# A change to a kernel

A Trainium2 kernel in raw Bass. Each change is traced through the code before it is run; then its result is given, and at the end why.

## The inputs

From the reference program:

~~~python
D_MODEL = 1024
BATCH = 1
SEQ = 256
DEPTH = 2
N_MEM = 256
GLA_HEADS = 4
GLA_DK = 64
GLA_DV = 128
GLA_RANK = 16
GLA_TAU = 16.0
GLA_CHUNK = 64
NSA_HEADS = 8
NSA_GROUPS = 2
NSA_DH = 64
CMP_LEN = 32
CMP_STRIDE = 16
CMP_HIDDEN = 256
SLC_LEN = 64
N_SEL = 8
WINDOW = 512
DIFF_HEADS = 8
DIFF_DH = 64
DIFF_DV = 128
XATTN_HEADS = 4
XATTN_DH = 64
D_FF = 2816
N_EXPERTS = 8
TOP_K = 2
Q_BLOCK = 128
EPS = 1e-6
NEG = -1e30
TINY = 1e-30
FORCE_SCORE = 1e4
GLA_SIZES = [GLA_HEADS * GLA_DK, GLA_HEADS * GLA_DK, GLA_HEADS * GLA_DV, GLA_HEADS * GLA_DV, GLA_RANK]
NSA_KV = NSA_GROUPS * NSA_DH
NSA_SIZES = [NSA_HEADS * NSA_DH, NSA_KV, NSA_KV, NSA_KV, NSA_KV, NSA_KV, NSA_KV, 3 * NSA_HEADS]
P0_SIZES = GLA_SIZES + NSA_SIZES
P0 = sum(P0_SIZES)
MIX0_OUT = GLA_HEADS * GLA_DV + NSA_HEADS * NSA_DH
P1_SIZES = [DIFF_HEADS * DIFF_DH] * 4 + [DIFF_HEADS * DIFF_DV]
P1 = sum(P1_SIZES)
MIX1_OUT = DIFF_HEADS * DIFF_DV
kernel_name = 'hybrid_gla_nsa_diffattn_moe'
~~~

The reference program's inputs, by name, type and shape:

~~~text
x: float32 [1, 256, 1024]
mem: float32 [1, 256, 1024]
mix_norm_0: float32 [1024]
w_in_0: float32 [1024, 2856]
gla_w_alpha_0: float32 [16, 256]
gla_b_alpha_0: float32 [256]
gla_out_norm_0: float32 [128]
nsa_cmp_pos_k_0: float32 [32, 64]
nsa_cmp_w1_k_0: float32 [2048, 256]
nsa_cmp_w2_k_0: float32 [256, 64]
nsa_cmp_pos_v_0: float32 [32, 64]
nsa_cmp_w1_v_0: float32 [2048, 256]
nsa_cmp_w2_v_0: float32 [256, 64]
w_out_0: float32 [1024, 1024]
xattn_norm_0: float32 [1024]
xattn_mem_norm_0: float32 [1024]
xattn_wq_0: float32 [1024, 256]
xattn_wk_0: float32 [1024, 256]
xattn_wv_0: float32 [1024, 256]
xattn_wo_0: float32 [256, 1024]
ffn_norm_0: float32 [1024]
ffn_w_gate_0: float32 [1024, 2816]
ffn_w_up_0: float32 [1024, 2816]
ffn_w_down_0: float32 [2816, 1024]
mix_norm_1: float32 [1024]
w_in_1: float32 [1024, 3072]
diff_lq1_1: float32 [64]
diff_lk1_1: float32 [64]
diff_lq2_1: float32 [64]
diff_lk2_1: float32 [64]
diff_out_norm_1: float32 [128]
w_out_1: float32 [1024, 1024]
xattn_norm_1: float32 [1024]
xattn_mem_norm_1: float32 [1024]
xattn_wq_1: float32 [1024, 256]
xattn_wk_1: float32 [1024, 256]
xattn_wv_1: float32 [1024, 256]
xattn_wo_1: float32 [256, 1024]
ffn_norm_1: float32 [1024]
moe_router_1: float32 [1024, 8]
moe_w_gate_1: float32 [8, 1024, 2816]
moe_w_up_1: float32 [8, 1024, 2816]
moe_w_down_1: float32 [8, 2816, 1024]
final_norm: float32 [1024]
~~~

## The kernel

This version passes the check below. Parts that the changes do not touch are left out, as marked.

~~~python
import math
from contextlib import ExitStack
import concourse.bass as bass
from concourse import mybir
F32 = mybir.dt.float32
F32R = mybir.dt.float32r
I32 = mybir.dt.int32
U8 = mybir.dt.uint8
ALU = mybir.AluOpType
ACT = mybir.ActivationFunctionType
AX = mybir.AxisListType.X
P = 128
D = 1024
DC = D // P
TT = 2
EPS = 1e-6
# ... lines 17 to 22 left out
FU = [512] * 5 + [256]
NE = 8
CMP = 15
# ... lines 26 to 29 left out
CV = dict(mix0=0, xat0=8, xmem0=16, ffn0=24, mix1=32, xat1=40, xmem1=48, ffn1=56, posk=64, posv=80,
          balpha=96, glan=98, diffn=99, rows=100)
OUTS = (["ct"] + [f"memT{j}" for j in range(4)]
        + [f"{w}{l}{j}" for l in range(2) for w in ("km", "vm") for j in range(2)]
# ... lines 34 to 40 stand in the diff
        + [f"h1_{j}" for j in range(4)] + ["xq0_0", "xq0_1"] + [f"xo0_{j}" for j in range(4)] + [f"xy0_{j}" for j in range(4)]
        + [f"h2_{j}" for j in range(4)]
# ... lines 43 to 49 stand in the diff
IDX = {n: i for i, n in enumerate(OUTS)}
assert len(IDX) == len(OUTS)
# ... lines 52 to 69 left out
def build(nc, a, out, upto):
    ctx = ExitStack()
    with ctx:
# ... lines 73 to 88 left out
        def sem(name):
            return ctx.enter_context(nc.semaphore(name))
# ... lines 91 to 96 left out
        X = sb("X", [P, TT, D])
        xn_base = sb.pos
        XN = sb("XN", [P, TT, D])
        ht_base = sb.pos
        HT = sb("HT", [P, DC, 256])
        ident = sb("ident", [P, P])
        CT = sb("CT", [P, CV["rows"]])
# ... lines 104 to 106 left out
        halfneg = sb("halfneg", [P, 8])
# ... lines 108 to 112 left out
        CX = sb("CX", [P, 32])
        rstd = sb("rstd", [P, 8])
        ot_base = sb.pos
        OT = sb("OT", [P, DC, 256])
        MK = sb("MK", [P, 8, P], U8)
        TP = [sb(f"TP{i}", [P, 2, 256]) for i in range(4)]
        PT = [sb(f"PT{i}", [P, 2, 2, P]) for i in range(4)]
        nb_base = sb.pos
        NB = sb("NB", [P, 8, 256])
# ... lines 122 to 127 left out
        QG, KG, LA, BG, EL1 = (l0(n, [P, 2, 256]) for n in ("QG", "KG", "LA", "BG", "EL1"))
        EL = [LA, EL1]
        VG, SR = (l0(n, [P, TT, 512]) for n in ("VG", "SR"))
        NQ = l0("NQ", [P, 4, 256])
# ... lines 132 to 135 left out
        QL = [r1(f"QL{i}", [P, 2, 256]) for i in range(2)]
        l0.pos = r1.pos
        RR = [l0(f"RR{w}", [P, 16, 2, CMP]) for w in "kv"]
# ... lines 139 to 143 left out
        GH = [l0(f"GH{w}", [P, 2, 2 * CMP]) for w in "kv"]
# ... lines 145 to 160 left out
        OD = l1("OD", [P, TT, D])
        SQ = l1("SQ", [P, D])
# ... lines 163 to 165 left out
        AB = [f0(f"AB{i}", [P, 512]) for i in range(2)]
# ... lines 167 to 169 left out
        HTL = f1("HTL", [P, DC, 256], F32R)
# ... lines 171 to 173 left out
        HTH = region(xn_base)("HTH", [P, DC, 256], F32R)
# ... lines 175 to 194 left out
        bank = [ctx.enter_context(nc.psum_tensor(f"bank{i}", [P, 512], F32)) for i in range(8)]
        landed = [sem(f"landed{i}") for i in range(RING)]
        slot_free = [sem(f"slot_free{i}") for i in range(RING)]
        bank_full = [sem(f"bank_full{i}") for i in range(4)]
        bank_free = [sem(f"bank_free{i}") for i in range(4)]
        x_in, mem_in, sv_in, small_in, grow_in, out_done = (
            sem(n) for n in ("x_in", "mem_in", "sv_in", "small_in", "grow_in", "out_done"))
        ident_ready, pool_const, nb_ready, mk_ready, pg_zero = (sem(n) for n in ("ident_ready", "pool_const", "nb_ready", "mk_ready", "pg_zero"))
        dve_const = sem("dve_const")
        pool_chain, dve_chain, act_chain, row_order = (sem(n) for n in ("pool_chain", "dve_chain", "act_chain", "row_order"))
        ss_ready, ms_ready, rstd_ready, xn_ready = (sem(n) for n in ("ss_ready", "ms_ready", "rstd_ready", "xn_ready"))
        act_ev, dve_ev = sem("act_ev"), sem("dve_ev")
        s_full, s_used, nm_ready, exp_done, p_ready, pt_full, pt_ready, pv_done = (
            sem(n) for n in ("s_full", "s_used", "nm_ready", "exp_done", "p_ready", "pt_full", "pt_ready", "pv_done"))
        r_ready, gh_ready, pc_ready = sem("r_ready"), sem("gh_ready"), sem("pc_ready")
        z_ready, e_ready, l_ready, b_ready, d_ready, el_ready, ql_ready, kl_ready, gl_full, gl_used = (
# ... lines 211 to 221 stand in the diff
        r_e, ch_ready, flag_ready, m_init, xg_ready, fin_ready, x_ready = (
            sem(n) for n in ("r_e", "ch_ready", "flag_ready", "m_init", "xg_ready", "fin_ready", "x_ready"))
# ... lines 224 to 226 left out
            def link(self, ins):
                self.n += 1
                ins.then_inc(self.s, 1)
                self.eng.wait_ge(self.s, self.n if self.it is None else self.it * self.per + self.n)
# ... lines 231 to 237 left out
        def slot(n, c, w):
            return ring[n % RING][:, 0:c * w].rearrange("p (c n) -> p c n", c=c)
# ... lines 240 to 277 left out
        def wait_full(eng, name):
            o = IDX[name]
            eng.wait_ge(bank_full[o % 4], o // 4 + 1)
            return bank[o % 4]
        def freed(ins, name):
            ins.then_inc(bank_free[IDX[name] % 4], 1)
# ... lines 284 to 369 left out
        def _(pe):
            mm, tr = nc.tensor.matmul, nc.tensor.transpose
            rows = Chain(pe, row_order)
            def open_out(name):
                o = IDX[name]
                if o >= 4:
                    pe.wait_ge(bank_free[o % 4], o // 4)
                return bank[o % 4]
            def full(ins, name):
                ins.then_inc(bank_full[IDX[name] % 4], 1)
            def wait_out(name):
                o = IDX[name]
                pe.wait_ge(bank_free[o % 4], o // 4 + 1)
# ... lines 383 to 534 left out
            for j in range(2):
                b = open_out(f"z{j}")
                full(mm(b[:, 0:256], WA[:, P * j:P * j + P], ATa[:, :], start=True, stop=True), f"z{j}")
            for k, name in enumerate(("ck", "cv")):
                b = open_out(name)
# ... lines 540 to 558 stand in the diff
            full(r, "c2v")
            b = open_out("sc")
            wait_out("c2k")
# ... lines 562 to 578 left out
            for s in range(19):
# ... lines 580 to 586 left out
                if s >= 3:
                    t, hp, br = nsa_unit(s - 3)
                    g = hp // 2
                    if s == 3:
                        wait_out("pct3")
                    extra = [(VC[:, g, :], PCT[:, 8 * t + 2 * hp + hh, :]) for hh in range(2)] if br else None
                    values_T(s - 3, f"n{t}{hp}", (VS, VW)[br], [64 * g, 64 * g], br == 0, br == 1, extra)
            def gla_scores(k, lev, kt, qt, q, kk):
# ... lines 595 to 603 left out
                r.then_inc(gl_full, 1)
# ... lines 605 to 609 left out
            for m in range(8):
                pe.wait_ge(ql_ready, m + 1)
                pe.wait_ge(kl_ready, m + 1)
# ... lines 613 to 615 left out
            for t in range(TT):
# ... lines 617 to 619 left out
                for h in range(4):
                    r = mm(b[:, P * h:P * h + P], PG[t][:, h, :], VG[:, t, P * h:P * h + P], start=True, stop=t == 0)
                    if t == 1:
                        r = mm(b[:, P * h:P * h + P], PG[2][:, h, :], VG[:, 0, P * h:P * h + P], start=False, stop=True)
                full(r, f"og{t}")
            for t in range(TT):
# ... lines 626 to 632 stand in the diff
            project_out([f"y{j}" for j in range(4)], 20, 8)
# ... lines 634 to 636 left out
            cross_attention(0, 24, U_X0)
# ... lines 638 to 645 stand in the diff
                    wh, wl = wsel(hi[c % CONV]), wsel(lo[c % CONV])
                    mm(b, ah, wh, start=start, stop=False)
                    mm(b, ah, wl, start=False, stop=False)
                    r = mm(b, al, wh, start=False, stop=stop)
# ... lines 650 to 655 stand in the diff
                    parts = 2 if n == 512 else 1
                    for kind, off in (("u", 1), ("g", 0)):
                        if u >= 1:
                            if kind == "u":
                                pe.wait_ge(f_a, 2 * u)
                            else:
                                pe.wait_ge(f_tl, 2 * u)
                        for h in range(parts):
                            ch = DC // parts
                            split_products(AT0[(kind, u, h)],
                                           [(bank[2 * t + off][:, 0:n], HTH[:, ch * h + c, P * t:P * t + P], HTL[:, ch * h + c, P * t:P * t + P],
                                             view(ch, n, c, 0, n), h + c == 0, h == parts - 1 and c == ch - 1)
                                            for t in range(TT) for c in range(ch)], False)
# ... lines 669 to 688 stand in the diff
            wait_out("h3_2")
            wait_out("h3_3")
            for hf in range(2):
                for w, name in enumerate(("q1", "q2", "k1", "k2")):
                    wait_landed(pe, DIFF_LOAD + 4 * hf + w)
                    for j in range(2):
                        project_T(f"d{name}{2 * hf + j}", DIFF_LOAD + 4 * hf + w, P * j, HT)
            for half in range(2):
                project_wide([f"dv{t}{half}" for t in range(TT)], DIFF_LOAD + 8 + 2 * half)
# ... lines 698 to 703 stand in the diff
                    p0 = 64 * (h % 2)
# ... lines 705 to 710 stand in the diff
                    name, last = attn_pv_group(u)
                    pe.wait_ge(pt_ready, u + 1)
                    b = open_out(name) if h % 4 == 0 else bank[IDX[name] % 4]
                    for kb in range(t + 1):
                        r = mm(b[:, P * (h % 4):P * (h % 4) + P], PT[u % 4][:, 0, kb, :], VD[:, kb, P * h:P * h + P], start=kb == 0, stop=kb == t)
                    if last:
# ... lines 717 to 730 stand in the diff
            if STOP == 3:
# ... lines 732 to 852 left out
        def step_slots(order, lag, s):
# ... lines 854 to 859 stand in the diff
        def ls(u, n=2):
            return small[:, 40 + 2 * (u % 4):40 + 2 * (u % 4) + n]
        @block.scalar
        def _(act):
            af = nc.scalar.activation
            chain = Chain(act, act_chain)
# ... lines 866 to 868 left out
            for key, name in gains:
                src = a[name].rearrange("(r n) -> r n", n=P)
                act.dma_start(TP[0][CV[key]:CV[key] + src.shape[0], 0, 0:P], src).then_inc(sv_in, 16)
# ... lines 872 to 874 left out
            def squares(n, src, junk):
                for t in range(TT):
                    if n >= 2:
                        act.wait_ge(x_ready, 2 * n - 3 + t)
                    af(junk(t), src[:, t, :], ACT.Square, accum_out=small[:, 2 * n + t:2 * n + t + 1]).then_inc(ss_ready, 1)
            def xsquares(n):
                squares(n, X, lambda t: XN[:, t, :])
            def out_norm(k):
                g = CV[GAINS[k]]
                for j in (0, 2):
                    b = wait_full(act, f"h{k}_{j}")
                    for c in range(2):
                        r = af(HT[:, 2 * j + c, :], b[:, 256 * c:256 * c + 256], ACT.Copy, scale=CT[:, g + 2 * j + c:g + 2 * j + c + 1])
                    freed(r, f"h{k}_{j}")
            def take(name, dst, src, func=ACT.Copy, scale=1.0, bias=None):
                b = wait_full(act, name)
                kw = {} if bias is None else {"bias": bias}
                freed(af(dst, src(b), func, scale=scale, **kw), name)
# ... lines 893 to 913 left out
            def cross_attention(l, base_u, k):
# ... lines 915 to 917 left out
                for s in range(7):
# ... lines 919 to 922 left out
                    if s >= 3:
                        q = s - 3
# ... lines 925 to 930 stand in the diff
            act.dma_start(WR[:, :, :], a["moe_router_1"].rearrange("(c p) n -> p c n", p=P)).then_inc(small_in, 16)
            for k, w in enumerate(("lq1", "lk1", "lq2", "lk2")):
# ... lines 933 to 940 stand in the diff
                    for c in range(2):
                        g = CV[f"xmem{l}"] + 2 * j + c
# ... lines 943 to 974 left out
            for t in range(TT):
                take(f"gv{t}", VG[:, t, :], lambda b: b[:, :])
            for t in range(TT):
# ... lines 978 to 985 stand in the diff
            af(PCC[:, :, 0:CMP], PCC[:, :, 0:CMP], ACT.Exp).then_inc(pc_e, 1)
            for j in range(4):
                take(f"pct{j}", PCT[:, 4 * j:4 * j + 4, :], lambda b: b[0:CMP, :].rearrange("p (a b) -> p a b", a=4))
            for s in range(19):
# ... lines 990 to 993 left out
# ... lines 994 to 1005 stand in the diff
# ... lines 1006 to 1009 left out
# ... lines 1010 to 1019 stand in the diff
# ... lines 1020 to 1022 left out
                af(hi[c % CONV][:, 0:w], ring[n % RING][:, 0:w], ACT.Copy).then_inc(hi_ready, 1)
            def act0(u):
                act.wait_ge(conv_used, step_slots(ORDER0, 1, u)[0][-1] + 1)
                for t in range(TT):
                    af(AB[t][:, 0:FU[u]], bank[2 * t][:, 0:FU[u]], ACT.Silu).then_inc(f_e, 1)
            def ath0(u):
                for t in range(TT):
                    act.wait_ge(f_t, 2 * u + t + 1)
                    j = FU[u] // P
                    af(ATH[t][:, 0:j, :].rearrange("p a b -> p (a b)"), bank[2 * t][:, 0:FU[u]], ACT.Copy).then_inc(f_th, 1)
# ... lines 1033 to 1058 left out
            for half in range(2):
                for t in range(TT):
                    take(f"dv{t}{half}", VD[:, t, 512 * half:512 * half + 512], lambda b: b[:, :])
# ... lines 1062 to 1079 stand in the diff
            cross_attention(1, U_X1, 4)
# ... lines 1081 to 1085 left out
            af(small[:, 56:58], small[:, 54:56], ACT.Exp).then_inc(r_e, 1)
# ... lines 1087 to 1103 left out
            def expert(i, past):
                it = i + past if past else i
                def split_hi_m(k):
# ... lines 1107 to 1109 left out
                    af(hi[k % CONV][:, :], ring[k % RING][:, :], ACT.Copy).then_inc(hi_ready, 1)
                for s in range(8):
# ... lines 1112 to 1114 left out
                    if s >= 2:
                        u = s - 2
                        act.wait_ge(m_t, it * 6 + (u + 1))
                        af(ATH[u % 2][:, 0:FU[u] // P, :].rearrange("p a b -> p (a b)"), bank[2 * (u % 2)][:, 0:FU[u]], ACT.Copy).then_inc(m_th, 1)
# ... lines 1119 to 1122 left out
                    if 1 <= s < 7:
# ... lines 1124 to 1126 left out
                        af(AB[u % 2][:, 0:FU[u]], bank[2 * (u % 2)][:, 0:FU[u]], ACT.Silu).then_inc(m_e, 1)
                    for k in up[3:] + down:
                        split_hi_m(k)
                    if s == 2:
                        act.wait_ge(st_full, it + 1)
                        af(SELT[:, :, :].rearrange("p a b -> p (a b)"), bank[6][:, 0:256], ACT.Copy)
                        af(WS[:, :], bank[6][:, 256:257], ACT.Copy).then_inc(st_done, 1)
# ... lines 1134 to 1148 left out
        def _(dve):
            v = nc.vector
            chain = Chain(dve, dve_chain)
            link = chain.link
            tt, ts = v.tensor_tensor, v.tensor_scalar
            def bc(ap, n):
                return ap.unsqueeze(2).broadcast_to([ap.shape[0], ap.shape[1], n])
            def normalise(n, src):
                for t in range(TT):
                    dve.wait_ge(ss_ready, 2 * n + t + 1)
                    ts(small[:, 16 + 2 * n + t:17 + 2 * n + t], small[:, 2 * n + t:2 * n + t + 1], 1.0 / D, EPS,
                       ALU.mult, ALU.add).then_inc(ms_ready, 1)
                    dve.wait_ge(rstd_ready, 2 * n + t + 1)
                    if n < 7:
                        ts(XN[:, t, :], src[:, t, :], rstd[:, t:t + 1], None, ALU.mult).then_inc(xn_ready, 1)
                    else:
                        v.scalar_tensor_tensor(XN[:, t, :], src[:, t, :], rstd[:, t:t + 1], FG[:, :], ALU.mult, ALU.mult).then_inc(fin_ready, 1)
            def out_norm(k):
                for j in (1, 3):
                    b = wait_full(dve, f"h{k}_{j}")
                    for c in range(2):
                        g = CV[GAINS[k]] + 2 * j + c
                        r = ts(HT[:, 2 * j + c, :], b[:, 256 * c:256 * c + 256], CT[:, g:g + 1], None, ALU.mult)
                    freed(r, f"h{k}_{j}")
# ... lines 1173 to 1198 left out
            link(v.tensor_copy(MK[:, :, :], MKf[:, :, :]))
# ... lines 1200 to 1205 stand in the diff
                    for c in range(2):
                        g = CV[f"xmem{l}"] + 2 * j + c
# ... lines 1208 to 1214 left out
            v.tensor_reduce(small[0:1, 48:50], lrow[:, 0::2, :], AX, ALU.add).then_inc(er_ready, 1)
            for k, name in enumerate(("kc", "vc")):
                o = IDX[name]
                dve.wait_ge(bank_free[o % 4], o // 4 + 1)
                for g in range(2):
                    for mh in range(2):
                        src = T2[k][:, g, 16 * mh:16 * mh + 240].rearrange("p (c m) -> p m c", m=16)[:, 0::2, :]
# ... lines 1222 to 1227 stand in the diff
            PC = PCC[:, :, 0:CMP]
            r = tt(out=PC, in0=bs, in1=CB[:, :, 0:CMP], op=ALU.add)
            freed(r, "sc")
            dve.wait_ge(bank_free[IDX["sc"] % 4], IDX["sc"] // 4 + 1)
            PM, PS = CX[:, 0:16], CX[:, 16:32]
            link(v.tensor_reduce(PM, PC, AX, ALU.max))
            tt(out=PC, in0=PC, in1=bc(PM, CMP), op=ALU.subtract).then_inc(pc_t, 1)
# ... lines 1235 to 1242 left out
            dve.wait_ge(bank_free[o % 4], o // 4 + 1)
            link(tt(out=PS, in0=PS, in1=GT[:, :, :].rearrange("p t (h b) -> p (t h) b", b=3)[:, :, 0], op=ALU.mult))
            tt(out=PC, in0=PC, in1=bc(PS, CMP), op=ALU.mult).then_inc(pc_ready, 1)
            def add_bias(u, h0, step):
# ... lines 1247 to 1250 left out
                T = TP[u % 4][:, :, 0:w]
                bias = NB[:, h0:h0 + 2, 256 - w:256] if step else NB[:, h0:h0 + 1, 256 - w:256].broadcast_to([P, 2, w])
                tt(out=T, in0=bank[4 + u % 2][:, 0:2 * w].rearrange("p (h w) -> p h w", h=2), in1=bias, op=ALU.add).then_inc(s_used, 1)
                dve.wait_ge(s_used, S_USED[u])
                v.tensor_reduce(nm(u), T, AX, ALU.max, negate=True).then_inc(nm_ready, 1)
# ... lines 1256 to 1264 left out
            for s in range(17):
                if s < 16:
                    add_bias(s, 2 * (s // 2 % 4), True)
                if s >= 1:
# ... lines 1269 to 1283 stand in the diff
            link(r)
            def take_scores(k, lev, dst):
                dve.wait_ge(gl_full, k + 1)
# ... lines 1287 to 1291 left out
                else:
# ... lines 1293 to 1308 stand in the diff
                        k += 1
                if m >= 2:
# ... lines 1311 to 1337 stand in the diff
                    r = tt(out=X[:, j // 2, 512 * (j % 2):512 * (j % 2) + 512], in0=X[:, j // 2, 512 * (j % 2):512 * (j % 2) + 512],
                           in1=b[:, :], op=ALU.add)
# ... lines 1340 to 1342 left out
            def finish():
                dve.wait_ge(x_ready, 2 * min(STOP + 1, 5))
                v.tensor_copy(XN[:, :, :], X[:, :, :]).then_inc(fin_ready, 2)
# ... lines 1346 to 1359 left out
            out_norm(1)
            cross_attention(0, U_X0)
# ... lines 1362 to 1370 stand in the diff
                w = loads[n][1] * loads[n][2]
                tt(out=lo[c % CONV][:, 0:w], in0=ring[n % RING][:, 0:w], in1=hi[c % CONV][:, 0:w].bitcast(F32), op=ALU.subtract).then_inc(lo_ready, 1)
            def act0(u):
                for t in range(TT):
                    dve.wait_ge(f_e, 2 * u + t + 1)
                    tt(out=AB[t][:, 0:FU[u]], in0=AB[t][:, 0:FU[u]], in1=bank[2 * t + 1][:, 0:FU[u]], op=ALU.mult).then_inc(f_a, 1)
            def atl0(u):
                for t in range(TT):
                    dve.wait_ge(f_th, 2 * u + t + 1)
                    j = FU[u] // P
                    tt(out=ATL[t][:, 0:j, :].rearrange("p a b -> p (a b)"), in0=bank[2 * t][:, 0:FU[u]],
                       in1=ATH[t][:, 0:j, :].rearrange("p a b -> p (a b)").bitcast(F32), op=ALU.subtract).then_inc(f_tl, 1)
# ... lines 1383 to 1405 left out
            out_norm(3)
            dve.wait_ge(r_e, 1)
# ... lines 1408 to 1417 stand in the diff
                    link(v.reciprocal(ls(u), ls(u)))
                    link(tt(out=ls(u)[:, 1:2], in0=ls(u)[:, 1:2], in1=small[:, 51:52], op=ALU.mult))
# ... lines 1420 to 1435 stand in the diff
            normalise(5, X)
            out_norm(4)
# ... lines 1438 to 1450 left out
            dve.wait_ge(bank_free[IDX["lg"] % 4], IDX["lg"] // 4 + 1)
# ... lines 1452 to 1461 left out
            tt(out=small[:, 54:56], in0=M2, in1=M1, op=ALU.subtract).then_inc(e_ready, 1)
# ... lines 1463 to 1480 left out
            dve.wait_ge(bank_free[IDX["rk"] % 4], IDX["rk"] // 4 + 1)
            ts(flag[:, :], CX[:, 10:11], float(P), None, ALU.is_gt).then_inc(flag_ready, 1)
# ... lines 1483 to 1524 left out
            def expert(i, past):
# ... lines 1526 to 1530 left out
                for s in range(8):
# ... lines 1532 to 1546 left out
                    if 1 <= s < 7:
                        u = s - 1
                        dve.wait_ge(m_e, it * 6 + (u + 1))
                        tt(out=AB[u % 2][:, 0:FU[u]], in0=AB[u % 2][:, 0:FU[u]], in1=bank[2 * (u % 2) + 1][:, 0:FU[u]], op=ALU.mult).then_inc(m_a, 1)
# ... lines 1551 to 1576 left out
        def _(pool):
            g = nc.gpsimd
            g.memset(ident[:, :], 0.0).then_inc(ident_ready, 1)
# ... lines 1580 to 1599 left out
            def root(n):
                for t in range(TT):
                    pool.wait_ge(ms_ready, 2 * n + t + 1)
                    g.tensor_tensor(out=rstd[:, t:t + 1], in0=small[:, 16 + 2 * n + t:17 + 2 * n + t], in1=halfneg[:, 0:1],
                                    op=ALU.pow).then_inc(rstd_ready, 1)
            root(0)
# ... lines 1606 to 1626 stand in the diff
                root(6)
# ... lines 1628 to 1651 left out
~~~

## The check

Each version is built for the chip and then run in the instruction-level simulator with its race detector on. The run must end, and the outputs must be finite and agree with the reference within bounds. A version can fail by a data race, a semaphore race, a deadlock, NaN or inf, wrong values, a read of memory that it has not written, or a refusal by the build. The simulator fills memory that was never written with NaN and refuses most reads of bytes that still belong to an earlier tile. The race detector takes semaphore waits and drains, with what follows from them, as order. Queue order serves between TensorE's matmuls and transposes, except in the row-tile case below; on another engine it does not order a compute instruction's write after an earlier compute instruction's read, whatever the distance. It also counts as data races, when nothing orders them, two engines on one PSUM bank and 32-partition quadrant, reads included; two matmuls from different row tiles of one tiling mode into one bank and quadrant; and two Pool instructions in which different Q7 cores both read or both write the same 16 partitions, the cores being counted from each operand's start partition. A wait on an engine's compute instruction covers its earlier compute instructions. Most reads of SBUF or PSUM bytes last written under another tensor's name are refused, padding included.

## Change 1, to the kernel above

~~~diff
--- before.py
+++ after.py
@@ -34,7 +34,7 @@
         + [f"h0_{j}" for j in range(4)]
         + ["a", "nq0", "nq1", "nq2", "nq3", "kc", "vc", "ks", "vs0", "vs1", "kw", "vw0", "vw1", "g0", "g1"]
         + ["gq0", "gq1", "gk0", "gk1", "gv0", "gv1", "gr0", "gr1", "z0", "z1"]
-        + ["ck", "cv", "c2k", "c2v", "sc", "pct0", "pct1", "pct2", "pct3"]
+        + ["ck", "cv", "ckT", "cvT", "c2k", "c2v", "sc", "pct0", "pct1", "pct2", "pct3"]
         + [f"n{t}{hp}" for t in range(2) for hp in range(4)]
         + ["og0", "og1", "ogT0", "ogT1"]
         + [f"y{j}" for j in range(4)]
@@ -43,7 +43,7 @@
         + [f"h3_{j}" for j in range(4)]
         + [f"d{w}{2 * hf + j}" for hf in range(2) for w in ("q1", "q2", "k1", "k2") for j in range(2)]
         + ["dv00", "dv10", "dv01", "dv11", "lam"]
-        + [f"od{t}{hq}" for t in range(2) for hq in range(2)] + [f"odT{t}{hq}" for t in range(2) for hq in range(2)]
+        + ["od00", "od01", "odT00", "od10", "odT01", "od11", "odT10", "odT11"]
         + [f"dy{j}" for j in range(4)]
         + [f"h4_{j}" for j in range(4)] + ["xq1_0", "xq1_1"] + [f"xo1_{j}" for j in range(4)] + [f"xy1_{j}" for j in range(4)]
         + [f"h5_{j}" for j in range(4)] + ["lg", "rk", "gb0", "gb1"])
@@ -211,11 +211,11 @@
             sem(n) for n in ("z_ready", "e_ready", "l_ready", "b_ready", "d_ready", "el_ready", "ql_ready", "kl_ready", "gl_full", "gl_used"))
         pc_t, pc_e = sem("pc_t"), sem("pc_e")
         pg_done, ogm, ogr, ogs, lams = sem("pg_done"), sem("ogm"), sem("ogr"), sem("ogs"), sem("lams")
-        er_ready = sem("er_ready")
+        er_ready, osq = sem("er_ready"), sem("osq")
         odm, odr, ods, odq = sem("odm"), sem("odr"), sem("ods"), sem("odq")
         hi_ready, lo_ready, conv_used = sem("hi_ready"), sem("lo_ready"), sem("conv_used")
         f_full, f_e, f_a, f_t, f_th, f_tl, f_y = (sem(n) for n in ("f_full", "f_e", "f_a", "f_t", "f_th", "f_tl", "f_y"))
-        hth, htl = sem("hth"), sem("htl")
+        hth = sem("hth")
         m_full, m_e, m_a, m_t, m_th, m_tl = (sem(n) for n in ("m_full", "m_e", "m_a", "m_t", "m_th", "m_tl"))
         m_y, m_ye, m_yl, sc_full, sc_add, st_full, st_done, ga_full, hgh, hgl, sel_ready = (
             sem(n) for n in ("m_y", "m_ye", "m_yl", "sc_full", "sc_add", "st_full", "st_done", "ga_full", "hgh", "hgl", "sel_ready"))
@@ -540,19 +540,24 @@
                 pe.wait_ge(r_ready, k + 1)
                 for h in range(2):
                     wait_landed(pe, 16 + 2 * k + h)
+                for m in range(16):
+                    w = slot(16 + 2 * k + m // 8, 8, 256)
+                    r = mm(b[0:30, 0:256], RR[k][:, m, :, :].rearrange("p g c -> p (g c)"), w[:, m % 8, :], start=m == 0, stop=m == 15)
+                full(r, name)
+            for k, name in enumerate(("ck", "cv")):
+                b = open_out(name + "T")
+                wait_out(name)
                 for jh in range(2):
-                    for m in range(16):
-                        w = slot(16 + 2 * k + m // 8, 8, 256)
-                        r = mm(b[:, 32 * jh:32 * jh + 30], w[:, m % 8, P * jh:P * jh + P], RR[k][:, m, :, :], start=m == 0, stop=m == 15)
-                full(r, name)
+                    r = tr(b[:, 32 * jh:32 * jh + 30], XN[0:30, k, P * jh:P * jh + P], ident[0:30, 0:30])
+                full(r, name + "T")
             b = open_out("c2k")
-            wait_out("ck")
+            wait_out("ckT")
             for half in range(2):
                 for jh in range(2):
                     r = mm(b[64 * half:64 * half + 64, 0:30], W2[0][:, jh, :], GH[0][:, jh, :], start=jh == 0, stop=jh == 1)
             full(r, "c2k")
             b = open_out("c2v")
-            wait_out("cv")
+            wait_out("cvT")
             for g in range(2):
                 for jh in range(2):
                     r = mm(b[0:CMP, 64 * g:64 * g + 64], GH[1][:, jh, CMP * g:CMP * g + CMP], W2[1][:, jh, :], start=jh == 0, stop=jh == 1)
@@ -626,7 +631,7 @@
                 b = open_out(f"ogT{t}")
                 pe.wait_ge(ogs, t + 1)
                 for h in range(4):
-                    r = tr(b[:, P * h:P * h + P], VG[:, t, P * h:P * h + P], ident[:, :])
+                    r = tr(b[:, P * h:P * h + P], SR[:, t, P * h:P * h + P], ident[:, :])
                 full(r, f"ogT{t}")
             wait_out("ogT0")
             wait_out("ogT1")
@@ -638,8 +643,8 @@
             if STOP == 1:
                 return
             norm_transposes(3)
-            pe.wait_ge(hth, 1)
-            pe.wait_ge(htl, 1)
+            for j in range(4):
+                wait_out(f"h2_{j}")
             def split_products(c, pairs, last):
                 pe.wait_ge(lo_ready, c + 1)
                 for b, ah, al, wsel, start, stop in pairs:
@@ -650,6 +655,12 @@
                 r.then_inc(conv_used, 1)
             def view(chunks, w, c, c0, c1):
                 return lambda x: x[:, 0:chunks * w].rearrange("p (c n) -> p c n", c=chunks)[:, c, c0:c1]
+            def transposes0(u):
+                for t in range(TT):
+                    pe.wait_ge(f_a, 2 * u + t + 1)
+                    for j in range(FU[u] // P):
+                        r = tr(bank[2 * t][:, P * j:P * j + P], AB[t][:, P * j:P * j + P], ident[:, :])
+                    r.then_inc(f_t, 1)
             for u in range(7):
                 if u < 6:
                     n = FU[u]
@@ -669,20 +680,16 @@
                 if u >= 1:
                     v = u - 1
                     jn = FU[v] // P
-                    if u == 1:
-                        pass
                     pe.wait_ge(f_tl, 2 * v + 2)
                     for h in range(jn // 2):
+                        if u == 5 and h == 1:
+                            transposes0(u)
                         split_products(AT0[("d", v, h)],
                                        [(bank[4 + 2 * t + nh][:, :], ATH[t][:, 2 * h + c, :], ATL[t][:, 2 * h + c, :],
                                          view(2, D, c, 512 * nh, 512 * nh + 512), v + h + c == 0, v == 5 and c == 1)
                                         for t in range(TT) for nh in range(2) for c in range(2)], False)
-                if u < 6:
-                    for t in range(TT):
-                        pe.wait_ge(f_a, 2 * u + t + 1)
-                        for j in range(FU[u] // P):
-                            r = tr(bank[2 * t][:, P * j:P * j + P], AB[t][:, P * j:P * j + P], ident[:, :])
-                        r.then_inc(f_t, 1)
+                if u < 5:
+                    transposes0(u)
             if STOP == 2:
                 return
             norm_transposes(4)
@@ -698,6 +705,14 @@
             b = open_out("lam")
             pe.wait_ge(lams, 1)
             full(mm(b[:, 0:1], ones[0:1, :], small[0:1, 50:51], start=True, stop=True), "lam")
+            def head_transposes(k):
+                pe.wait_ge(ods, k + 1)
+                name = f"odT{k // 2}{k % 2}"
+                b = open_out(name)
+                for j in range(4):
+                    h = 4 * (k % 2) + j
+                    r = tr(b[:, P * j:P * j + P], OD[:, k // 2, P * h:P * h + P], ident[:, :])
+                full(r, name)
             for s in range(19):
                 if s < 16:
                     t, h = s // 8, s % 8
@@ -705,6 +720,8 @@
                     scores(U_D + s, [(QD[p0:p0 + 64, i, h // 2, P * t:P * t + P], KD[p0:p0 + 64, i, h // 2, 0:width(U_D + s)]) for i in range(2)])
                 if 2 <= s < 18:
                     prob_transposes(U_D + s - 2, 1)
+                if s >= 10 and s % 4 == 2:
+                    head_transposes((s - 10) // 4)
                 if s >= 3:
                     u = U_D + s - 3
                     t, h = (s - 3) // 8, (s - 3) % 8
@@ -717,14 +734,7 @@
                         full(r, name)
                     else:
                         r.then_inc(pv_done, 1)
-            for t in range(TT):
-                pe.wait_ge(ods, t + 1)
-                for hq in range(2):
-                    b = open_out(f"odT{t}{hq}")
-                    for k in range(4):
-                        h = 4 * hq + k
-                        r = tr(b[:, P * k:P * k + P], OD[:, t, P * h:P * h + P], ident[:, :])
-                    full(r, f"odT{t}{hq}")
+            head_transposes(3)
             wait_out("odT10")
             wait_out("odT11")
             project_out([f"dy{j}" for j in range(4)], DIFF_LOAD + 12, 8)
@@ -854,6 +864,7 @@
             up = [k for k, x in enumerate(order) if x[0] != "d" and x[1] == s]
             down = [k for k, x in enumerate(order) if x[0] == "d" and x[1] == s - lag]
             return up, down
+        G2 = [NQ[:, 2 * t:2 * t + 2, :].rearrange("p a b -> p (a b)") for t in range(TT)]
         GAINS = ("mix0", "xat0", "ffn0", "mix1", "xat1", "ffn1")
         def nm(u, n=2):
             return small[:, 32 + 2 * (u % 4):32 + 2 * (u % 4) + n]
@@ -925,6 +936,7 @@
                         take(f"xo{l}_{q}", OT[:, q % 2, P * (q // 2):P * (q // 2) + P], lambda b: b[:, 0:P])
             act.wait_ge(mem_in, 16)
             squares(0, XN, lambda t: OT[:, 4 * t:4 * t + 4, :].rearrange("p a b -> p (a b)"))
+            take("ct", CT[:, :], lambda b: b[:, 0:CV["rows"]])
             act.dma_start(WA[:, :], a["gla_w_alpha_0"]).then_inc(small_in, 16)
             for k, w in enumerate("kv"):
                 act.dma_start(W2[k][:, :, :], a[f"nsa_cmp_w2_{w}_0"].rearrange("(c p) n -> p c n", p=P)).then_inc(small_in, 16)
@@ -933,8 +945,8 @@
                 act.dma_start(lrow[:, k, :], a[f"diff_{w}_1"].rearrange("(a n) -> a n", a=1)).then_inc(small_in, 16)
             act.wait_ge(x_in, 16)
             squares(1, X, lambda t: HT[:, 4 * t:4 * t + 4, :].rearrange("p a b -> p (a b)"))
-            take("ct", CT[:, :], lambda b: b[:, 0:CV["rows"]])
             act.wait_ge(bank_free[0], 1)
+            act.wait_ge(ss_ready, 4)
             for j in (0, 2):
                 b = wait_full(act, f"memT{j}")
                 for l, dst in enumerate((HT, OT)):
@@ -978,8 +990,18 @@
                 take(f"gr{t}", SR[:, t, :], lambda b: b[:, :], func=ACT.Silu)
             for j in range(2):
                 take(f"z{j}", LA[:, j, :], lambda b: b[:, 0:256], func=ACT.Identity, bias=CT[:, CV["balpha"] + j:CV["balpha"] + j + 1])
+            act.wait_ge(z_ready, 1)
+            chain.link(af(EL1[:, :, :], EL1[:, :, :], ACT.Exp, scale=-1.0))
+            af(EL1[:, :, :], EL1[:, :, :], ACT.Ln, bias=1.0).then_inc(l_ready, 1)
+            def decay(m):
+                act.wait_ge(d_ready, m + 1)
+                af(EL[m % 2][:, :, :], EL[m % 2][:, :, :], ACT.Exp, scale=-1.0).then_inc(el_ready, 1)
+            decay(0)
+            decay(1)
             for k, name in enumerate(("ck", "cv")):
-                take(name, GH[k][:, :, :], lambda b: b[:, 0:64].rearrange("p (j n) -> p j n", j=2)[:, :, 0:30], func=ACT.Gelu_apprx_tanh)
+                take(name, XN[0:30, k, 0:256], lambda b: b[0:30, 0:256], func=ACT.Gelu_apprx_tanh)
+            for k, name in enumerate(("ckT", "cvT")):
+                take(name, GH[k][:, :, :], lambda b: b[:, 0:64].rearrange("p (j n) -> p j n", j=2)[:, :, 0:30])
             take("c2k", KC[:, :], lambda b: b[:, 0:30])
             take("c2v", VC[:, :, :], lambda b: b[0:CMP, 0:P].rearrange("p (g d) -> p g d", g=2))
             act.wait_ge(pc_t, 1)
@@ -994,12 +1016,11 @@
                 if s >= 4 and s % 2 == 0:
                     k = (s - 4) // 2
                     take(f"n{k // 4}{k % 4}", OT[:, 4 + k % 4, P * (k // 4):P * (k // 4) + P], lambda b: b[:, 0:P])
-            act.wait_ge(z_ready, 1)
-            chain.link(af(EL1[:, :, :], EL1[:, :, :], ACT.Exp, scale=-1.0))
-            af(EL1[:, :, :], EL1[:, :, :], ACT.Ln, bias=1.0).then_inc(l_ready, 1)
-            for m in range(8):
-                act.wait_ge(d_ready, m + 1)
-                af(EL[m % 2][:, :, :], EL[m % 2][:, :, :], ACT.Exp, scale=-1.0).then_inc(el_ready, 1)
+            for m in range(2, 8):
+                decay(m)
+            for t in range(TT):
+                b = wait_full(act, f"og{t}")
+                af(G2[t], b[:, :], ACT.Square).then_inc(osq, 1)
             for t in range(TT):
                 take(f"ogT{t}", OT[:, 0:4, P * t:P * t + P], lambda b: b[:, :].rearrange("p (a b) -> p a b", a=4),
                      scale=CT[:, CV["glan"]:CV["glan"] + 1])
@@ -1010,10 +1031,14 @@
             if STOP == 1:
                 return
             xsquares(3)
-            out_norm(2)
-            for j in (2, 3):
-                act.wait_ge(bank_free[IDX[f"h2_{j}"] % 4], IDX[f"h2_{j}"] // 4 + 1)
-            af(HTH[:, :, :], HT[:, :, :], ACT.Copy).then_inc(hth, 1)
+            for j in range(4):
+                b = wait_full(act, f"h2_{j}")
+                if j == 0:
+                    wait_full(act, "h2_3")
+                for c in range(2):
+                    g = CV["ffn0"] + 2 * j + c
+                    r = af(HTH[:, 2 * j + c, :], b[:, 256 * c:256 * c + 256], ACT.Copy, scale=CT[:, g:g + 1])
+                r.then_inc(hth, 1)
             def split_hi(c):
                 n = FFN0_LOAD + c
                 wait_landed(act, n)
@@ -1062,18 +1087,21 @@
             act.wait_ge(er_ready, 1)
             af(small[0:1, 52:54], small[0:1, 48:50], ACT.Exp).then_inc(r_e, 1)
             take("lam", small[:, 51:52], lambda b: b[:, 0:1])
+            def head_copy(k):
+                t, hq = k // 2, k % 2
+                take(f"odT{t}{hq}", OT[:, 4 * hq:4 * hq + 4, P * t:P * t + P], lambda b: b[:, :].rearrange("p (a b) -> p a b", a=4),
+                     scale=CT[:, CV["diffn"]:CV["diffn"] + 1])
             for s in range(20):
                 if s < 16:
                     exps(U_D + s, False)
                 if 2 <= s < 18:
                     copy_pt(U_D + s - 2, 1)
-                if s >= 7 and (s - 7) % 4 == 0:
+                if s >= 7 and s % 4 == 3:
                     k = (s - 7) // 4
                     take(f"od{k // 2}{k % 2}", OD[:, k // 2, 512 * (k % 2):512 * (k % 2) + 512], lambda b: b[:, :])
-            for t in range(TT):
-                for hq in range(2):
-                    take(f"odT{t}{hq}", OT[:, 4 * hq:4 * hq + 4, P * t:P * t + P], lambda b: b[:, :].rearrange("p (a b) -> p a b", a=4),
-                         scale=CT[:, CV["diffn"]:CV["diffn"] + 1])
+                if s >= 11 and s % 4 == 3:
+                    head_copy((s - 11) // 4)
+            head_copy(3)
             if STOP == 3:
                 return
             xsquares(5)
@@ -1200,6 +1228,7 @@
             dve.wait_ge(mem_in, 16)
             normalise(0, XN)
             dve.wait_ge(bank_free[0], 1)
+            dve.wait_ge(ss_ready, 4)
             for j in (1, 3):
                 b = wait_full(dve, f"memT{j}")
                 for l, dst in enumerate((HT, OT)):
@@ -1222,6 +1251,34 @@
                         pos = CT[:, CV["pos" + "kv"[k]] + 8 * mh:CV["pos" + "kv"[k]] + 8 * mh + 8]
                         r = tt(out=RR[k][:, 8 * mh:8 * mh + 8, g, :], in0=src, in1=bc(pos, CMP), op=ALU.add)
                 r.then_inc(r_ready, 1)
+            dve.wait_ge(bank_free[IDX["z1"] % 4], IDX["z1"] // 4 + 1)
+            v.scalar_tensor_tensor(EL1[:, :, :], LA[:, :, :], -1.0, LA[:, :, :], ALU.mult, ALU.max).then_inc(z_ready, 1)
+            dve.wait_ge(l_ready, 1)
+            link(v.scalar_tensor_tensor(LA[:, :, :], LA[:, :, :], 0.0, EL1[:, :, :], ALU.min, ALU.subtract))
+            link(ts(LA[:, :, :], LA[:, :, :], 1.0 / 16.0, None, ALU.mult))
+            link(v.memset(EL1[:, :, :], 1.0))
+            for j in range(2):
+                r = v.tensor_tensor_scan(BG[:, j, :], EL1[:, j, :], LA[:, j, :], 0.0, ALU.mult, ALU.add)
+            link(r)
+            def distances(m):
+                L = 1 << m
+                if m >= 2:
+                    dve.wait_ge(kl_ready, m - 1)
+                    dve.wait_ge(ql_ready, m - 1)
+                bv = BG[:, :, :].rearrange("p a (n l) -> p (a n) l", l=2 * L)
+                ev = EL[m % 2][:, :, :].rearrange("p a (n l) -> p (a n) l", l=2 * L)
+                ref = bv[:, :, L - 1:L].broadcast_to([P, 256 // L, 2 * L])
+                link(tt(out=ev, in0=bv, in1=ref, op=ALU.subtract))
+                v.scalar_tensor_tensor(EL[m % 2][:, :, :], EL[m % 2][:, :, :], -1.0, EL[m % 2][:, :, :], ALU.mult, ALU.max).then_inc(d_ready, 1)
+            def decayed_queries(m):
+                if m >= 2:
+                    dve.wait_ge(gl_full, 2 * m)
+                dve.wait_ge(el_ready, m + 1)
+                tt(out=QL[m % 2][:, :, :], in0=QG[:, :, :], in1=EL[m % 2][:, :, :], op=ALU.mult).then_inc(ql_ready, 1)
+            for m in range(2):
+                distances(m)
+            for m in range(2):
+                decayed_queries(m)
             b = wait_full(dve, "sc")
             dve.wait_ge(nb_ready, 1)
             bs = b[:, 0:256].rearrange("p (h c) -> p h c", c=16)[:, :, 0:CMP]
@@ -1269,15 +1326,6 @@
                     t, hp, br = (s - 1) // 8, (s - 1) // 2 % 4, (s - 1) % 2
                     gate = GT[:, t, :].rearrange("p (h b) -> p h b", b=3)[:, 2 * hp:2 * hp + 2, 1 + br]
                     scale_probs(s - 1, gate)
-            dve.wait_ge(bank_free[IDX["z1"] % 4], IDX["z1"] // 4 + 1)
-            v.scalar_tensor_tensor(EL1[:, :, :], LA[:, :, :], -1.0, LA[:, :, :], ALU.mult, ALU.max).then_inc(z_ready, 1)
-            dve.wait_ge(l_ready, 1)
-            link(v.scalar_tensor_tensor(LA[:, :, :], LA[:, :, :], 0.0, EL1[:, :, :], ALU.min, ALU.subtract))
-            link(ts(LA[:, :, :], LA[:, :, :], 1.0 / 16.0, None, ALU.mult))
-            link(v.memset(EL1[:, :, :], 1.0))
-            for j in range(2):
-                r = v.tensor_tensor_scan(BG[:, j, :], EL1[:, j, :], LA[:, j, :], 0.0, ALU.mult, ALU.add)
-            link(r)
             wait_full(dve, "n13")
             for t in range(3):
                 r = v.memset(PG[t][:, :, :], 0.0)
@@ -1293,16 +1341,8 @@
                     v.copy_predicated(dst[:, :, :], MK[:, lev:lev + 1, :].broadcast_to([P, 4, P]), src).then_inc(gl_used, 1)
             k = 0
             for m in range(10):
-                if m < 8:
-                    L = 1 << m
-                    if m >= 2:
-                        dve.wait_ge(kl_ready, m - 1)
-                        dve.wait_ge(ql_ready, m - 1)
-                    bv = BG[:, :, :].rearrange("p a (n l) -> p (a n) l", l=2 * L)
-                    ev = EL[m % 2][:, :, :].rearrange("p a (n l) -> p (a n) l", l=2 * L)
-                    ref = bv[:, :, L - 1:L].broadcast_to([P, 256 // L, 2 * L])
-                    link(tt(out=ev, in0=bv, in1=ref, op=ALU.subtract))
-                    v.scalar_tensor_tensor(EL[m % 2][:, :, :], EL[m % 2][:, :, :], -1.0, EL[m % 2][:, :, :], ALU.mult, ALU.max).then_inc(d_ready, 1)
+                if 2 <= m < 8:
+                    distances(m)
                 if m == 0:
                     for t in range(TT):
                         take_scores(k, 0, PG[t])
@@ -1311,27 +1351,19 @@
                     for t in range(TT if m < 9 else 1):
                         take_scores(k, m - 1 if m < 9 else None, PG[t] if m < 9 else PG[2])
                         k += 1
-                if m < 8:
-                    if m >= 2:
-                        dve.wait_ge(gl_full, 2 * m)
-                    dve.wait_ge(el_ready, m + 1)
-                    tt(out=QL[m % 2][:, :, :], in0=QG[:, :, :], in1=EL[m % 2][:, :, :], op=ALU.mult).then_inc(ql_ready, 1)
+                if 2 <= m < 8:
+                    decayed_queries(m)
             v.memset(small[:, 58:59], 0.0).then_inc(pg_done, 3)
-            wait_full(dve, "og1")
-            G2 = NQ[:, 0:2, :].rearrange("p a b -> p (a b)")
             for t in range(TT):
                 b = wait_full(dve, f"og{t}")
-                freed(v.tensor_copy(VG[:, t, :], b[:, :]), f"og{t}")
-                o = IDX[f"og{t}"]
-                dve.wait_ge(bank_free[o % 4], o // 4 + 1)
-                link(tt(out=G2, in0=VG[:, t, :], in1=VG[:, t, :], op=ALU.mult))
-                G3 = G2.rearrange("p (h n) -> p h n", h=4)
-                link(v.tensor_reduce(CX[:, 0:4], G3, AX, ALU.add))
-                ts(CX[:, 0:4], CX[:, 0:4], 1.0 / P, EPS, ALU.mult, ALU.add).then_inc(ogm, 1)
+                dve.wait_ge(osq, t + 1)
+                freed(tt(out=SR[:, t, :], in0=b[:, :], in1=SR[:, t, :], op=ALU.mult), f"og{t}")
+                link(v.tensor_reduce(CX[:, 8 * t:8 * t + 4], G2[t].rearrange("p (h n) -> p h n", h=4), AX, ALU.add))
+                ts(CX[:, 8 * t:8 * t + 4], CX[:, 8 * t:8 * t + 4], 1.0 / P, EPS, ALU.mult, ALU.add).then_inc(ogm, 1)
+            for t in range(TT):
                 dve.wait_ge(ogr, t + 1)
-                V3 = VG[:, t, :].rearrange("p (h n) -> p h n", h=4)
-                link(tt(out=V3, in0=V3, in1=bc(CX[:, 4:8], P), op=ALU.mult))
-                tt(out=VG[:, t, :], in0=VG[:, t, :], in1=SR[:, t, :], op=ALU.mult).then_inc(ogs, 1)
+                V3 = SR[:, t, :].rearrange("p (h n) -> p h n", h=4)
+                tt(out=V3, in0=V3, in1=bc(CX[:, 8 * t + 4:8 * t + 8], P), op=ALU.mult).then_inc(ogs, 1)
             def add_residual(names):
                 for j in range(4):
                     b = wait_full(dve, names[j])
@@ -1362,9 +1394,14 @@
             if STOP == 1:
                 return finish()
             normalise(3, X)
-            out_norm(2)
-            dve.wait_ge(hth, 1)
-            tt(out=HTL[:, :, :], in0=HT[:, :, :], in1=HTH[:, :, :].bitcast(F32), op=ALU.subtract).then_inc(htl, 1)
+            for j in range(4):
+                dve.wait_ge(hth, j + 1)
+                b = wait_full(dve, f"h2_{j}")
+                for c in range(2):
+                    g = CV["ffn0"] + 2 * j + c
+                    r = v.scalar_tensor_tensor(HTL[:, 2 * j + c, :], b[:, 256 * c:256 * c + 256], CT[:, g:g + 1],
+                                               HTH[:, 2 * j + c, :].bitcast(F32), ALU.mult, ALU.subtract)
+                freed(r, f"h2_{j}")
             def split_lo(c):
                 n = FFN0_LOAD + c
                 dve.wait_ge(hi_ready, c + 1)
@@ -1408,10 +1445,27 @@
             link(ts(small[0:1, 50:51], small[0:1, 53:54], -LAMBDA_INIT, None, ALU.add))
             tt(out=small[0:1, 50:51], in0=small[0:1, 50:51], in1=small[0:1, 52:53], op=ALU.subtract).then_inc(lams, 1)
             dve.wait_ge(bank_free[IDX["lam"] % 4], IDX["lam"] // 4 + 1)
-            for s in range(17):
+            def head_squares(k):
+                o = IDX[f"od{k // 2}{k % 2}"]
+                dve.wait_ge(bank_free[o % 4], o // 4 + 1)
+                V = OD[:, k // 2, 512 * (k % 2):512 * (k % 2) + 512]
+                if k >= 1:
+                    dve.wait_ge(odm, k)
+                link(tt(out=SQ[:, 0:512], in0=V, in1=V, op=ALU.mult))
+                link(v.tensor_reduce(CX[:, 0:4], SQ[:, 0:512].rearrange("p (h n) -> p h n", h=4), AX, ALU.add))
+                ts(CX[:, 0:4], CX[:, 0:4], 1.0 / P, EPS, ALU.mult, ALU.add).then_inc(odm, 1)
+            def head_norm(k):
+                dve.wait_ge(odr, k + 1)
+                V3 = OD[:, k // 2, 512 * (k % 2):512 * (k % 2) + 512].rearrange("p (h n) -> p h n", h=4)
+                tt(out=V3, in0=V3, in1=bc(CX[:, 4:8], P), op=ALU.mult).then_inc(ods, 1)
+            for s in range(22):
                 if s < 16:
                     add_bias(U_D + s, s % 8, False)
-                if s >= 1:
+                if s >= 8 and s % 4 == 0:
+                    head_squares((s - 8) // 4)
+                if s >= 9 and s % 4 == 1:
+                    head_norm((s - 9) // 4)
+                if 1 <= s < 17:
                     u = U_D + s - 1
                     dve.wait_ge(exp_done, u + 1)
                     w = width(u)
@@ -1420,16 +1474,6 @@
                     A0, A1 = TP[u % 4][:, 0, 0:w], TP[u % 4][:, 1, 0:w]
                     link(ts(A0, A0, ls(u)[:, 0:1], None, ALU.mult))
                     v.scalar_tensor_tensor(A0, A1, ls(u)[:, 1:2], A0, ALU.mult, ALU.add).then_inc(p_ready, 1)
-            for t in range(TT):
-                for hq in range(2):
-                    o = IDX[f"od{t}{hq}"]
-                    dve.wait_ge(bank_free[o % 4], o // 4 + 1)
-                link(tt(out=SQ[:, :], in0=OD[:, t, :], in1=OD[:, t, :], op=ALU.mult))
-                link(v.tensor_reduce(CX[:, 0:8], SQ[:, :].rearrange("p (h n) -> p h n", h=8), AX, ALU.add))
-                ts(CX[:, 0:8], CX[:, 0:8], 1.0 / P, EPS, ALU.mult, ALU.add).then_inc(odm, 1)
-                dve.wait_ge(odr, t + 1)
-                V3 = OD[:, t, :].rearrange("p (h n) -> p h n", h=8)
-                tt(out=V3, in0=V3, in1=bc(CX[:, 8:16], P), op=ALU.mult).then_inc(ods, 1)
             add_residual([f"dy{j}" for j in range(4)])
             if STOP == 3:
                 return finish()
@@ -1606,21 +1650,23 @@
             root(1)
             for m in range(8):
                 pool.wait_ge(el_ready, m + 1)
+                if m == 0:
+                    wait_full(pool, "cv")
                 if m >= 2:
                     pool.wait_ge(gl_full, 2 * m)
                 g.tensor_tensor(out=KL[m % 2][:, :, :], in0=KG[:, :, :], in1=EL[m % 2][:, :, :], op=ALU.mult).then_inc(kl_ready, 1)
             for t in range(TT):
                 pool.wait_ge(ogm, t + 1)
-                g.tensor_tensor(out=CX[:, 4:8], in0=CX[:, 0:4], in1=halfneg[:, 0:4], op=ALU.pow).then_inc(ogr, 1)
+                g.tensor_tensor(out=CX[:, 8 * t + 4:8 * t + 8], in0=CX[:, 8 * t:8 * t + 4], in1=halfneg[:, 0:4], op=ALU.pow).then_inc(ogr, 1)
             if STOP >= 1:
                 root(2)
             if STOP >= 2:
                 root(3)
             if STOP >= 3:
                 root(4)
-                for t in range(TT):
-                    pool.wait_ge(odm, t + 1)
-                    g.tensor_tensor(out=CX[:, 8:16], in0=CX[:, 0:8], in1=halfneg[:, 0:8], op=ALU.pow).then_inc(odr, 1)
+                for k in range(4):
+                    pool.wait_ge(odm, k + 1)
+                    g.tensor_tensor(out=CX[:, 4:8], in0=CX[:, 0:4], in1=halfneg[:, 0:4], op=ALU.pow).then_inc(odr, 1)
             if STOP >= 4:
                 root(5)
             if STOP >= 5:
~~~

### Trace

1. Hunks in order.
- OUTS gains `ckT`, `cvT`, and the od/odT names are interleaved.
- New sem `osq`; `htl` is dropped.
- PE compression now writes `[30,256]`, then transposes it.
- `ogT` reads `SR`.
- PE FFN waits use `wait_out("h2_j")`; `transposes0` is split out.
- PE gets `head_transposes`.
- `G2` is two views of `NQ`.
- ACT: `ct` taken early, decay(0..1) early, gelu into `XN`, `Square` into `G2`, `HTH` straight from PSUM, `head_copy`.
- DVE: `ss_ready` 4, early GLA set-up, new og norm, `HTL` from PSUM, `head_squares`/`head_norm`.
- Pool: wait on `cv`, CX columns, four odm rounds.

2. `ct` and the junk tiles. squares(0) writes OT and squares(1) writes HT, and the memT results land in both. The `bank_free[0]` wait used to follow squares(1). Does it still protect HT? No, since `take("ct", ...)` now precedes squares(1). The added `wait_ge(ss_ready, 4)` on ACT and DVE closes it: 2+2 increments, with xsquares(2) later. Of ACT's work the take of `ct` needs only the sv DMAs already queued on ACT, so it closes no cycle.

3. Compression shapes. `RR[k][:, m]` is [128,2,15], flattened to [128,30] stationary; moving is [128,256]; the output is 30 partitions by 256 columns, 1 KiB of one bank. Start at m=0, stop at m=15, one group. Gelu goes to `XN[0:30, k, 0:256]`. The transpose input is [30,128] with identity 30x30, giving [128,30] at columns 0 and 32, and the GH view `[:, :, 0:30]` over 64 columns matches. Gelu is elementwise, so applying it before the transpose gives the same values.

4. Is XN free then? Its last reader is PE for the h0 transposes, before ck on the same queue; ACT writes after `wait_full("ck")`. PE reads after `wait_out("ck")` and `wait_out("cv")`. The later XN junk by xsquares(2) follows ACT's wait on `cvT` full.

5. Banks there: ck, cv, ckT, cvT, c2k, c2v, sc. ckT needs z0 free, cvT z1, c2k ck, c2v cv, sc ckT, pct0 cvT. ACT takes them in that order. GH is covered by `wait_out("ckT")` and `wait_out("cvT")`. No cycle: ACT waits z_ready, l_ready's operands and d_ready before ck; DVE gives these after `bank_free` of z1, which ACT has already passed, and r_ready is earlier on DVE.

6. GLA set-up early. DVE: z_ready, l_ready 1, linked LA steps, scan linked, distances(0) in LA, distances(1) in EL1. Scan reads of both precede `link(r)`. decay(0), decay(1) wait d_ready 1 and 2. QL(0), QL(1) wait el_ready 1 and 2. Distances(2) overwrites EL[0]: `kl_ready` 1 and `ql_ready` 1 cover both readers. QL at m=2 waits gl_full 4: k=0,1 for level 0, k=2,3 for the first decayed level. The counts are unchanged through m=7 (gl_full 14).

7. KL and QL are now written before the NSA units. Do they share bytes with a live tile? QL precedes RR (`l0.pos = r1.pos`), so not RR. KL's declaration and r1's base are left out; Pool waits `wait_full(pool, "cv")`, after which PE has finished with both RR tiles. Nothing printed shows an overlap with NSA tiles; this stays open. KG and QG writes are covered by el_ready, which follows z_ready from DVE.

8. Og norm. Old code waited og1 because VG was overwritten while PE read it. Now SR is written, and PE does not read SR until ogs. ACT squares og0 into NQ[0:2] and og1 into NQ[2:4]; NQ's PE readers precede og. DVE reads the same bank only after `osq` t+1, so there is no bank conflict: ACT on og1 and DVE on og0 are different banks. DVE alone frees, after ACT's read. CX: t=0 uses 0:4 and 4:8, t=1 uses 8:12 and 12:16; Pool matches. SR read-after-write: the `link` on the reduce covers the product for each t. The product order (o·silu)·rstd is mathematically the same.

9. FFN0 input. HTH is at xn_base, 8192 bytes, exactly XN. ACT's first write waits for h2_3 full, so all PE reads of XN are done. DVE waits hth j+1, then reads bank h2_j; ACT is then on j+1. `scalar_tensor_tensor` has one PSUM tensor, an SBUF pointer scalar and an SBUF tensor, which is legal. HTL = b·g − HTH. DVE frees each bank once, and PE's four `wait_out` calls cover HTL and, through hth, HTH.

10. `transposes0(5)` sits between h=0 and h=1 of v=4. After f_t, ACT writes ATH columns 0:2 (FU[5]=256) while PE's h=1 reads columns 2 and 3. A clash? Columns 0 and 1 were read in h=0, earlier on PE, and f_t covers that. The same holds for ATL. Bank 0 and 2 reads are finished by f_a 11 and 12. For u=0..4 the order is as before; u=6 waits f_tl 12. ACT/DVE step order is left out; a cycle would require act0(5) to be queued behind a split needing (d,4,1) used, which nothing printed shows.

11. Diff attention, PE opening order: od00 s=3, od01 s=7, odT00 s=10, od10 s=11, odT01 s=14, od11 s=15, odT10 s=18, odT11 after. This equals OUTS. Open waits: odT00 on dv11, od10 on lam, odT01 on od00 (ACT s=7), od11 on od01 (ACT s=11), odT10 on odT00 (ACT s=11), odT11 on od10 (ACT s=15), dy0 on odT01. All are earlier.

12. Cycle check for k=0. od00 is full at PE s=6, ACT takes it at s=7, DVE squares at s=8 after add_bias(8), norm at s=9, PE transposes at s=10. DVE's scaling of unit 7 at s=8 waits only on ACT s=7, which needs PE s=7. Middle, k=2: full at PE s=14, ACT 15, DVE 16 and 17, PE 18. Last, k=3: full at PE 18, ACT 19, DVE 20 and 21, then `head_transposes(3)`. Range 22 includes 21. `1 <= s < 17` bounds the scaling.

13. CX and SQ reuse. head_squares(1) writes CX[0:4]; Pool's read of round 0 ended before odr 1, waited at s=9. Pool's second write to CX[4:8] follows odm 2, after head_norm(0). `dve.wait_ge(odm, k)` covers DVE's own prior writer. OT is written from s=11; its earlier PE readers came before the diff attention.

14. The two added names shift later outputs by two banks. The printed waits on them use IDX; raw banks 0 to 3 in FFN0 follow all four h2 frees. The MoE entry is left out.

15. No printed fault was found. The riskiest access is the early KL/QL write, guarded for RR by the `cv` wait but with unseen placement; next is the ATH overwrite, closed by the column split. The forecast is that the version should pass.

Verdict before the run: it passes the check (chance of passing: 77 in 100).

### Result

The version passed the check.

## Why change 1 passed

A near version failed with a data race:

~~~text
RaceCondition: Single-core race (core 0)
WRITE(HT_68) without proper synchronization with prior op WRITE(HT_68) which is Activation instruction #25, but this WRITE is only synchronized with Activation instructions through #16.
Prior Instruction I-4803 : ACT Activation wait:S[x_in]>=16 out=[dt.float32@HT_68_set:[[2048, 128], [1, 1024]], dt.float32@small_71_set+2:[[64, 128], [1, 1]]] in=[dt.float32@X_66_set:[[2048, 128], [1, 1024]], 0, 1, 0] func=ActivationFunctionType.Square  update:S[ss_ready]++1
[cut]
~~~

From that version to this one:

~~~diff
--- before.py
+++ after.py
@@ -1229,4 +1229,5 @@
             normalise(0, XN)
             dve.wait_ge(bank_free[0], 1)
+            dve.wait_ge(ss_ready, 4)
             for j in (1, 3):
                 b = wait_full(dve, f"memT{j}")
~~~

The easiest place to break is HT at the start. `squares(1, X, ...)` on ACT uses HT as its junk output, and DVE later writes its `memT1` and `memT3` parts into HT. Before the change, `take("ct", ...)` stood after both squares, so DVE's `dve.wait_ge(bank_free[0], 1)` also covered the HT writes. The change moves that take between `squares(0, ...)` and `squares(1, ...)`. The same wait now covers only the OT junk writes. `dve.wait_ge(ss_ready, 4)` restores the order: ACT alone increments `ss_ready`, twice per call, so 4 means both writes of `squares(1)` are complete. ACT's own HT writes have a matching `act.wait_ge(ss_ready, 4)`.

The near version lacks only DVE's wait. Its message names a Square, I-4803, writing HT_68 from X_66 after `x_in`. It is Activation instruction #25, while the later HT write is ordered only through #16. That the later write is DVE's memT write is likely, since the message prints only the prior instruction.

The rule comes from the check: semaphore waits and what follows from them give order, and a wait on an engine's compute instruction covers its earlier compute instructions, not later ones. The architecture page says that engines run in parallel and synchronise only through semaphores. On a chip (not run) a late `x_in` could let the squares overwrite memory activations already in HT.

The trace in hindsight. The forecast was right. Step 2 decided it: it saw that `bank_free[0]` no longer follows `squares(1)`, and closed HT with the count of 4. The last step ranked KL/QL and ATH as the riskiest instead, though the near run shows the HT wait was needed.

Step 5 is false in "ACT takes them in that order": its list includes `sc`, which DVE reads and releases with `freed(r, "sc")`.

Step 2's "needs only the sv DMAs", step 7's KL placement and its cover for KG and QG writes, and step 10's ACT/DVE order rest on left-out lines. The pass settles the KL placement and the feared cycle for the simulator only.

To carry over. When an instruction whose semaphore release other engines wait on is moved earlier, list the instructions it used to follow and check that each waiter still has a wait covering their writes, junk outputs included.
